# A change to a kernel

A Trainium2 kernel in raw Bass. Each change is traced through the code before it is run; then its result is given, and at the end why.

## The inputs

From the reference program:

~~~python
D_MODEL = 1024
BATCH = 1
SEQ = 1024
DEPTH = 2
DEC_BATCH = 8
DEC_SEQ = 1
PAST_LEN = 4096
PAGE_SIZE = 128
HEAD_DIM = 64
N_HEADS = 8
N_KV = 2
GQA_G = N_HEADS // N_KV
WINDOW = 128
BLK = WINDOW
ROPE_THETA = 10000.0
R_HEADS = 4
R_DK = 128
R_DV = 128
HGRN_CHUNK = 64
ATTN_W = N_HEADS * HEAD_DIM
KV_W = N_KV * HEAD_DIM
R_KW = R_HEADS * R_DK
R_VW = R_HEADS * R_DV
MIX_W = ATTN_W + R_VW
P_IN = ATTN_W + 2 * KV_W + 2 * R_KW + 2 * R_VW
N_MEM = 256
X_HEADS = 4
X_HEAD_DIM = D_MODEL // X_HEADS
D_FF = 2816
CONV_W = 3
EPS = 1e-6
kernel_name = 'hymba_swa_hgrn2_memxattn_convffn_step'
_drawn_inputs = setup_inputs
def setup_inputs(seed: int = 0) -> dict:
    key = jax.random.key(seed)
    ks = jax.random.split(key, 32)
    nrm = jax.random.normal
    f32 = jnp.float32
    w_buf = min(WINDOW, PAST_LEN)
    def gain(k, shape):
        return 1.0 + 0.05 * nrm(k, shape, f32)
    return {
        'x_prompt': nrm(ks[0], (BATCH, SEQ, D_MODEL), f32),
        'x_sample': nrm(ks[1], (DEC_BATCH, DEC_SEQ, D_MODEL), f32),
        'cache_win_k': nrm(ks[2], (DEPTH, DEC_BATCH, w_buf, N_KV, HEAD_DIM), f32),
        'cache_win_v': nrm(ks[3], (DEPTH, DEC_BATCH, w_buf, N_KV, HEAD_DIM), f32),
        'cache_mem_k': nrm(ks[4], (DEPTH, DEC_BATCH, N_MEM, X_HEADS, X_HEAD_DIM), f32),
        'cache_mem_v': nrm(ks[5], (DEPTH, DEC_BATCH, N_MEM, X_HEADS, X_HEAD_DIM), f32),
        'state_hgrn': 0.3 * nrm(ks[6], (DEPTH, DEC_BATCH, R_HEADS, R_DK, R_DV), f32),
        'cache_ffn_conv': nrm(ks[7], (DEPTH, DEC_BATCH, CONV_W - 1, 2 * D_FF), f32),
        'mem_prompt': nrm(ks[8], (BATCH, N_MEM, D_MODEL), f32),
        'w_in': nrm(ks[9], (DEPTH, D_MODEL, P_IN), f32) * D_MODEL ** -0.5,
        'w_o': nrm(ks[10], (DEPTH, MIX_W, D_MODEL), f32) * MIX_W ** -0.5,
        'attn_sinks': 0.5 * nrm(ks[11], (DEPTH, N_HEADS), f32),
        'lb_logits': 0.5 * nrm(ks[12], (DEPTH, R_KW), f32),
        'hgrn_norm': gain(ks[13], (DEPTH, R_VW)),
        'w_xq': nrm(ks[14], (DEPTH, D_MODEL, D_MODEL), f32) * D_MODEL ** -0.5,
        'w_xk': nrm(ks[15], (DEPTH, D_MODEL, D_MODEL), f32) * D_MODEL ** -0.5,
        'w_xv': nrm(ks[16], (DEPTH, D_MODEL, D_MODEL), f32) * D_MODEL ** -0.5,
        'w_xo': nrm(ks[17], (DEPTH, D_MODEL, D_MODEL), f32) * D_MODEL ** -0.5,
        'w_up': nrm(ks[18], (DEPTH, D_MODEL, 2 * D_FF), f32) * D_MODEL ** -0.5,
        'conv_w': nrm(ks[19], (DEPTH, CONV_W, 2 * D_FF), f32) * CONV_W ** -0.5,
        'conv_b': 0.02 * nrm(ks[20], (DEPTH, 2 * D_FF), f32),
        'w_down': nrm(ks[21], (DEPTH, D_FF, D_MODEL), f32) * D_FF ** -0.5,
        'g_pre_mix': gain(ks[22], (DEPTH, D_MODEL)),
        'g_post_mix': gain(ks[23], (DEPTH, D_MODEL)),
        'g_pre_x': gain(ks[24], (DEPTH, D_MODEL)),
        'g_post_x': gain(ks[25], (DEPTH, D_MODEL)),
        'g_mem': gain(ks[26], (DEPTH, D_MODEL)),
        'g_pre_ffn': gain(ks[27], (DEPTH, D_MODEL)),
        'g_post_ffn': gain(ks[28], (DEPTH, D_MODEL)),
    }
def setup_inputs(seed=0):
    import zlib
    import numpy as np
    out = dict(_drawn_inputs(seed))
    spreads = {}
    factors = {'attn_sinks': 5.726, 'conv_b': 2.79}
    for name, (base, spread) in spreads.items():
        noise = np.random.default_rng([zlib.crc32(name.encode()), seed]).standard_normal(out[name].shape)
        drawn = base * np.exp(spread * noise) if base else spread * noise
        out[name] = __import__('jax').numpy.asarray(drawn.astype(out[name].dtype))
    for name, factor in factors.items():
        out[name] = (out[name] * factor).astype(out[name].dtype)
    return out
~~~

## The kernel

This version passes the check below. Parts that the changes do not touch are left out, as marked.

~~~python
from contextlib import ExitStack
import numpy as np
import concourse.bass as bass
from concourse import mybir
F32 = mybir.dt.float32
F32R = mybir.dt.float32r
BF16 = mybir.dt.bfloat16
U8 = mybir.dt.uint8
ALU = mybir.AluOpType
ACT = mybir.ActivationFunctionType
AX = mybir.AxisListType
P = 128
D = 1024
SEQ = 1024
NS = 8
T = SEQ + NS
NCH = 3
CH = T // NCH
DEPTH = 2
KT = D // P
HD = 64
# ... lines 22 to 29 left out
NMEM = 256
XH = 4
DFF = 2816
FT = DFF // P
# ... lines 34 to 44 left out
S_FFN = S_XO + N_XO
# ... lines 46 to 49 left out
class Chain:
    def __init__(self, sem):
        self.sem, self.n, self.eng = sem, 0, None
    def __call__(self, ins):
        self.n += 1
        ins.then_inc(self.sem, 1)
        self.eng.wait_ge(self.sem, self.n)
def build_program(nc, io):
    ctx = ExitStack()
    with ctx:
# ... lines 60 to 66 left out
        def sem(name):
            passing.append(stage_sems.enter_context(nc.semaphore(name)))
            return passing[-1]
# ... lines 70 to 72 left out
        Y = sb("Y", [P, KT, T])
        w_raw = sb("w_raw", [P, 2, 1024])
        w_hi = sb("w_hi", [P, 2, 1024], F32R)
        w_lo = sb("w_lo", [P, 2, 1024], F32R)
# ... lines 77 to 80 left out
        ones = sb("ones", [P, P])
# ... lines 82 to 88 left out
        ps = ctx.enter_context(nc.psum_tensor("ps", [P, 8, 512], F32))
# ... lines 90 to 92 left out
        w_used = lasting_sem("w_used")
        act_c, dve_c, pe_c, pool_c = (Chain(lasting_sem(n)) for n in ("act_step", "dve_step", "pe_step", "pool_step"))
        done = {"raw": 0, "hi": 0, "lo": 0}
        def slab_source(l, n):
# ... lines 97 to 107 left out
            if n < S_MEM:
# ... lines 109 to 111 left out
                for g in range(2):
                    rows = w[256 * g:256 * g + 256, c0:c0 + P].rearrange("(j p) f -> p j f", p=HD)
# ... lines 114 to 125 left out
            kind, j = ffn_order[n - S_FFN]
# ... lines 127 to 144 left out
        def split_hi(eng, upto):
            for n in range(done["hi"], min(upto, N_SLABS)):
                eng.wait_ge(raw_loaded[n % 2], 48 * (n // 2 + 1))
                if n >= 2:
                    eng.wait_ge(w_used, n - 1)
                nc.scalar.activation(w_hi[:, n % 2, :], w_raw[:, n % 2, :], ACT.Copy).then_inc(hi_done, 1)
            done["hi"] = max(done["hi"], min(upto, N_SLABS))
# ... lines 152 to 157 left out
        def mm3(out, whi, wlo, mhi, mlo, start, stop):
            nc.tensor.matmul(out, whi, mhi, start=start, stop=False)
            nc.tensor.matmul(out, whi, mlo, start=False, stop=False)
            return nc.tensor.matmul(out, wlo, mhi, start=False, stop=stop)
        def project(pe, n, bank):
# ... lines 163 to 168 left out
            last.then_inc(w_used, 1)
# ... lines 170 to 190 left out
        with ExitStack() as ph:
            def tmp(name, shape, dt=F32):
                return ph.enter_context(nc.sbuf_tensor(name, shape, dt))
            rows = tmp("x_rows", [P, 3, D])
# ... lines 195 to 199 left out
            consts_in, rows_in, rows_done = sem("consts_in"), [sem(f"rows_in{i}") for i in range(3)], sem("rows_done")
            x_copied, lb_in, lb_ready, lb_sub, lb_exped = (sem(n) for n in (
# ... lines 202 to 205 left out
            with nc.Block() as block:
                @block.sync
                def _(sp):
# ... lines 209 to 212 left out
                    for i in range(n_tiles):
# ... lines 214 to 216 left out
                        sp.dma_start(rows[0:m, i % 3, :], src).then_inc(rows_in[i % 3], 16)
# ... lines 218 to 261 left out
        def stage_parameters(l):
            with ExitStack() as ph:
                grow = ph.enter_context(nc.sbuf_tensor("g_rows", [N_GROWS, P], F32))
                crow = ph.enter_context(nc.sbuf_tensor("c_rows", [2 * FT, 4, P], F32))
                g_in, c_in, gc_ready = sem("g_in"), sem("c_in"), sem("gc_ready")
# ... lines 267 to 298 left out
        def stage_norm(name, l, post, pre, next_slab):
            with ExitStack() as ph:
# ... lines 301 to 303 left out
                sq_ready, mean_ready, rt_ready, rt_used, x_ready, hh_ready = (
                    sem(f"{name}_{s}") for s in ("sq", "mean", "root", "rt_used", "x", "hh"))
# ... lines 306 to 310 left out
                with nc.Block() as block:
# ... lines 312 to 318 left out
                    def _(act):
                        def square(i):
                            kind, c = runs[i]
# ... lines 322 to 365 left out
                    def _(dve):
# ... lines 367 to 385 left out
                        def scale(i, c):
                            dve.wait_ge(rt_ready, i + 1)
                            nc.vector.reciprocal(rs[:, CH * c:CH * c + CH], rt[:, i % 2, :]).then_inc(rt_used, 1)
# ... lines 389 to 397 left out
        def stage_qkv(l, q, kT, v):
            with ExitStack() as ph:
                def tmp(name, shape, dt=F32):
                    return ph.enter_context(nc.sbuf_tensor(name, shape, dt))
# ... lines 402 to 405 left out
                qkv_out, sw_used, tables_in, w_rows, rows_copied, win_out = (sem(n) for n in (
                    "qkv_out", "sw_used", "tables_in", "w_rows", "rows_copied", "win_out"))
                swapped = [sem(f"swapped{i}") for i in range(2)]
                S0 = S_QKV
                order = [0, 1, 2, 3, 4]
                with nc.Block() as block:
                    @block.sync
                    def _(sp):
                        sp.dma_start(cos[:], io["c_cos"]).then_inc(tables_in, 16)
                        sp.dma_start(sin[:], io["c_sin"]).then_inc(tables_in, 16)
                        for i in range(N_QKV):
                            load_slabs(sp, l, S0 + 2 + i)
                            if i < 5:
# ... lines 419 to 421 left out
                                for b in range(4):
                                    a = b ^ 1
                                    sp.dma_start(sw[32 * b:32 * b + 32, i % 2, :],
                                                 Y[32 * a:32 * a + 32, i, :]).then_inc(swapped[i % 2], 16)
# ... lines 426 to 435 left out
                    def _(act):
                        split_hi(act, S0 + N_QKV)
                        act.wait_ge(w_rows, 1)
                        nc.scalar.activation(kw[:], ps[:, 6, 0:P], ACT.Copy).then_inc(rows_copied, 1)
                        nc.scalar.activation(ks[:], ps[0:NS, 6, P:2 * P], ACT.Copy).then_inc(rows_copied, 1)
                        nc.scalar.activation(vs[:], ps[0:NS, 6, 2 * P:3 * P], ACT.Copy).then_inc(rows_copied, 1)
# ... lines 442 to 453 left out
                    def _(dve):
                        dve_c.eng = dve
                        def evacuate(i):
                            dve.wait_ge(w_used, S0 + i + 1)
# ... lines 458 to 460 left out
                        def rope(i):
# ... lines 462 to 465 left out
                            nc.vector.tensor_tensor(out, Y[:, i, :], sw[:, i % 2, :], ALU.add).then_inc(sw_used, 1)
# ... lines 467 to 472 left out
        def attention_blocks(name, groups, scale, bufs, masked, next_load, score_mms, pv_mms, evacuate_out):
            S, PT, small = bufs
            sc_ready, sc_used, neg_ready, exp_ready, p_ready, turned, pt_ready, pv_done, o_used = (
                sem(f"{name}_{s}") for s in ("scores", "scores_used", "negmax", "exp", "probs", "turned", "turned_copied",
# ... lines 477 to 484 left out
            with nc.Block() as block:
# ... lines 486 to 489 left out
                def _(pe):
# ... lines 491 to 495 left out
                    def turn(g):
# ... lines 497 to 503 left out
                        last.then_inc(turned, 1)
# ... lines 505 to 518 left out
                def _(dve):
                    dve_c.eng = dve
                    def before(g):
                        dve.wait_ge(sc_ready, g + 1)
                        if g >= 2:
                            dve.wait_ge(turned, g - 1)
# ... lines 525 to 561 left out
                def _(act):
# ... lines 563 to 572 left out
                    def copy(g):
                        act.wait_ge(turned, g + 1)
# ... lines 575 to 577 left out
                        nc.scalar.activation(PT[:, g % 2, :].rearrange("p (a q) -> p a q", a=2)[:, h0:h1, :],
                                             ps[:, 4 + h0:4 + h1, :], ACT.Copy).then_inc(pt_ready, 1)
# ... lines 580 to 589 left out
        def stage_window(l, q, kT, v):
            with ExitStack() as ph:
                def tmp(name, shape, dt=F32):
                    return ph.enter_context(nc.sbuf_tensor(name, shape, dt))
                vtok = tmp("v_rows", [P, NB, P])
                S = tmp("win_scores", [P, 2, 1024])
                PT = tmp("win_probsT", [P, 2, 1024])
# ... lines 597 to 599 left out
                v_turned, v_copied, sinks_in, v_out = sem("v_turned"), sem("v_copied"), sem("sinks_in"), sem("v_out")
                with nc.Block() as block:
# ... lines 602 to 618 left out
                    def _(act):
                        act.wait_ge(v_turned, 1)
                        nc.scalar.activation(vtok[:].rearrange("p (a b) d -> p a (b d)", a=2), ps[:, 0:2, :],
                                             ACT.Copy).then_inc(v_copied, 1)
                groups = [([1] if g < NKV else [0, 1]) for g in range(NB * NKV)]
                def score_mms(g, sv):
                    b, kv = divmod(g, NKV)
                    rows = slice(HD * kv, HD * kv + HD)
# ... lines 627 to 655 left out
                sT = PT[:, 1, 0:64]
                prow = PT[0:64, 1, 128:128 + P + 1]
                prod = PT[:, 1, 320:352]
                pT = PT[:, 1, 384:448]
# ... lines 660 to 662 left out
                kv_in, kc_turned, kc_copied, sT_ready, sT_copied, rows_ready, neg_s, exp_s, p_s, pT_ready, pT_copied, o_s, prod_s \
                    = (sem(f"ws_{n}") for n in ("kv_in", "kc_turned", "kc_copied", "sT", "sT_copied", "rows", "neg", "exp",
                                                "p", "pT", "pT_copied", "o", "prod"))
                with nc.Block() as block:
# ... lines 667 to 673 left out
                    def _(pe):
# ... lines 675 to 687 left out
                        last.then_inc(sT_ready, 1)
# ... lines 689 to 694 left out
                        last.then_inc(rows_ready, 1)
                        pe.wait_ge(p_s, 1)
                        nc.tensor.transpose(ps[:, 7, 0:64], prow[:, 0:P], ident[0:64, 0:64])
                        nc.tensor.matmul(ps[:, 0, 0:64], ones[0:64, :], dg, start=True, stop=True).then_inc(pT_ready, 1)
                        pe.wait_ge(pT_copied, 1)
# ... lines 700 to 717 left out
                    def _(dve):
# ... lines 719 to 721 left out
                        dve.wait_ge(sT_ready, 1)
                        nc.vector.tensor_copy(sT.rearrange("p (k c) -> p k c", k=NKV), ps[:, 2:4, 0:32]).then_inc(sT_copied, 1)
                        dve.wait_ge(rows_ready, 1)
# ... lines 725 to 738 left out
                        dve.wait_ge(pT_ready, 1)
                        nc.vector.tensor_copy(pT, ps[:, 7, 0:64]).then_inc(pT_copied, 1)
# ... lines 741 to 748 left out
        def stage_hgrn(l):
            with ExitStack() as ph:
                def tmp(name, shape, dt=F32):
                    return ph.enter_context(nc.sbuf_tensor(name, shape, dt))
# ... lines 753 to 764 left out
                s = {n: sem(f"hg_{n}") for n in names_}
                half_bank = ps[:, 6:8, :]
                for r in range(RH):
                    n0 = S_HGRN + 4 * r
                    with nc.Block() as block:
# ... lines 770 to 795 left out
                        def _(dve):
                            dve_c.eng = dve
                            for i, dst in enumerate((Q, K, V, Gt)):
                                dve.wait_ge(w_used, n0 + i + 1)
# ... lines 800 to 808 left out
                    with nc.Block() as block:
# ... lines 810 to 821 left out
                        def _(pe):
# ... lines 823 to 875 left out
                            nc.tensor.matmul(ps[:, 4, 0:NS], ones[:], bl[:], start=True, stop=True).then_inc(s["mean"], 1)
                        @block.scalar
                        def _(act):
                            act_c.eng = act
                            act.wait_ge(s["vt"], r + 1)
                            nc.scalar.activation(vtok[:].rearrange("p (a c) -> p a c", a=2), ps[:, 0:2, :], ACT.Copy)\
                                .then_inc(s["vt_copied"], 1)
                            for lv in range(1, LEVELS + 1):
                                act.wait_ge(s["e"], LEVELS * r + lv)
                                nc.scalar.activation(E[:], E[:], ACT.Exp).then_inc(s["exp"], 1)
# ... lines 886 to 891 left out
                            nc.scalar.activation(ktok[:].rearrange("p (a c) -> p a c", a=2), ps[:, 2:4, :], ACT.Copy)\
# ... lines 893 to 905 left out
                        def _(dve):
                            dve_c.eng = dve
                            dve_c(nc.vector.tensor_tensor_scan(B[:, 0:SEQ], restart[:], B[:, 0:SEQ], 0.0, ALU.mult, ALU.add))
                            def level_sources(lv):
                                hf = 1 << (lv - 1)
                                bv = B[:, 0:SEQ].rearrange("p (n h) -> p n h", h=2 * hf)
                                mid = bv[:, :, hf - 1:hf].to_broadcast([P, SEQ // (2 * hf), hf])
                                ev = E[:].rearrange("p (n h) -> p n h", h=2 * hf)
                                nc.vector.tensor_tensor(ev[:, :, 0:hf], mid, bv[:, :, 0:hf], ALU.subtract)
                                nc.vector.tensor_tensor(ev[:, :, hf:2 * hf], bv[:, :, hf:2 * hf], mid, ALU.subtract)\
                                    .then_inc(s["e"], 1)
                            for lv in range(LEVELS + 1):
                                i = (LEVELS + 1) * r + lv
                                if lv:
                                    hf = 1 << (lv - 1)
                                    level_sources(lv)
                                    dve.wait_ge(s["exp"], LEVELS * r + lv)
                                    if lv >= 2:
                                        dve.wait_ge(s["lvl"], i)
                                    def halves(t, k):
                                        return t.rearrange("p (n h) -> p n h", h=2 * hf)[:, :, hf * k:hf * k + hf]
# ... lines 927 to 982 left out
                            y = Y[:, 4 + r, :]
# ... lines 984 to 989 left out
        def stage_project(name, l, n0, count, split_first, scaled):
            out, hi_ready, lo_ready = sem(f"{name}_out"), sem(f"{name}_hi"), sem(f"{name}_lo")
            with nc.Block() as block:
# ... lines 993 to 1007 left out
                def _(act):
                    if split_first:
                        for k in range(KT):
                            nc.scalar.activation(hh[:, k, :], Y[:, k, :], ACT.Copy).then_inc(hi_ready, 1)
                    for i in range(count):
                        split_hi(act, min(n0 + i + 2, n0 + count))
                        if not scaled:
                            act.wait_ge(w_used, n0 + i + 1)
                            nc.scalar.activation(tokens3(Y[:, i, :]), ps[:, 3 * (i % 2):3 * (i % 2) + 3, 0:CH],
                                                 ACT.Copy).then_inc(out, 1)
                @block.vector
                def _(dve):
                    if split_first:
                        for k in range(KT):
                            dve.wait_ge(hi_ready, k + 1)
                            nc.vector.tensor_tensor(hl[:, k, :], Y[:, k, :], hh[:, k, :].bitcast(F32), ALU.subtract)\
                                .then_inc(lo_ready, 1)
                    if scaled:
                        for i in range(count):
                            dve.wait_ge(w_used, n0 + i + 1)
                            nc.vector.tensor_tensor(tokens3(Y[:, i, :]), ps[:, 3 * (i % 2):3 * (i % 2) + 3, 0:CH],
                                                    tokens3(rs[:]), ALU.mult).then_inc(out, 1)
        def stage_memory(l, mkT, mv):
            with ExitStack() as ph:
                def tmp(name, shape, dt=F32):
                    return ph.enter_context(nc.sbuf_tensor(name, shape, dt))
                mem = tmp("mem_rows", [P, 2, D])
                mh, ml = tmp("mem_hi", [P, KT, NMEM], F32R), tmp("mem_lo", [P, KT, NMEM], F32R)
                mstat = tmp("mem_stat", [P, 3, 2])
                mem_in, turned, m_hi, m_lo, m_sq, m_root, m_rs, kv_copied, k_turned, mem_out, k_acc, v_acc = (
                    sem(f"mem_{n}") for n in ("in", "turned", "hi", "lo", "sq", "root", "rs", "kv_copied", "k_turned", "out",
                                              "k", "v"))
                with nc.Block() as block:
# ... lines 1041 to 1053 left out
                    def _(pe):
# ... lines 1055 to 1059 left out
                        last.then_inc(turned, 1)
                        pe.wait_ge(m_lo, KT)
                        for n in range(S_MEM, S_XQ):
# ... lines 1063 to 1066 left out
                            for a in range(2):
                                for h in range(2):
# ... lines 1069 to 1072 left out
                                    w1, w2 = w_hi[:, n % 2, sl], w_lo[:, n % 2, sl]
# ... lines 1074 to 1076 left out
                            last.then_inc(w_used, 1)
# ... lines 1078 to 1082 left out
                        last.then_inc(k_turned, 1)
                    @block.scalar
                    def _(act):
# ... lines 1086 to 1091 left out
                        act.wait_ge(turned, 1)
                        for k in range(KT):
                            nc.scalar.activation(mh[:, k, :], ps[:, k // 2, 256 * (k % 2):256 * (k % 2) + 256], ACT.Copy,
                                                 scale=gT[:, G_MEM + k:G_MEM + k + 1]).then_inc(m_hi, 1)
                        for which in range(2):
                            for k in range(KT):
                                n = S_MEM + KT * which + k
                                split_hi(act, min(n + 2, S_XQ))
                            act.wait_ge(w_used, S_MEM + KT * which + KT)
                            act.wait_ge(m_rs, 1)
                            dst = mv if which else mem
                            for a in range(2):
                                b = 4 - 4 * which + 2 * a
                                nc.scalar.activation(dst[:, a, :].rearrange("p (h c) -> p h c", h=2), ps[:, b:b + 2, :], ACT.Copy,
                                                     scale=mstat[:, 2, a:a + 1]).then_inc(kv_copied, 1)
                        act.wait_ge(k_turned, 1)
                        nc.scalar.activation(mkT[:].rearrange("p (b k) t -> p b (k t)", k=2), ps[:, 4:8, :], ACT.Copy)
# ... lines 1109 to 1120 left out
        def stage_cross(l, mkT, mv):
            with ExitStack() as ph:
                S = ph.enter_context(nc.sbuf_tensor("x_scores", [P, 2, 1024], F32))
                PT = ph.enter_context(nc.sbuf_tensor("x_probsT", [P, 2, 1024], F32))
                small = ph.enter_context(nc.sbuf_tensor("x_small", [P, 2, 8, 4], F32))
                x_hi = sem("x_hi")
                def score_mms(g, sv):
                    for h in range(XH):
                        for d in range(2):
                            last = nc.tensor.matmul(sv[:, h, :], Y[:, 2 * h + d, P * g:P * g + P], mkT[:, 2 * h + d, :],
# ... lines 1131 to 1141 left out
                def evacuate_out(who, eng, g, pv_done, o_used):
                    src = ps[:, 6:8, :].rearrange("p b (k q) -> p b k q", k=4)
                    hi = hh[:, :, P * g:P * g + P].rearrange("p (b k) q -> p b k q", b=2)
                    lo = hl[:, :, P * g:P * g + P].rearrange("p (b k) q -> p b k q", b=2)
                    if who == "act":
                        eng.wait_ge(pv_done, g + 1)
                        for b in range(2):
                            nc.scalar.activation(hi[:, b], src[:, b], ACT.Copy).then_inc(x_hi, 1)
                    else:
                        eng.wait_ge(x_hi, 2 * g + 2)
                        dve_c(nc.vector.tensor_tensor(lo[:, 0], src[:, 0], hi[:, 0].bitcast(F32), ALU.subtract))
                        nc.vector.tensor_tensor(lo[:, 1], src[:, 1], hi[:, 1].bitcast(F32), ALU.subtract).then_inc(o_used, 1)
# ... lines 1154 to 1174 stand in the diff
                    def _(sp):
                        for i in range(2 * NS):
                            which, b = divmod(i, NS)
                            last = i - RING
                            if 0 <= last < NS:
                                sp.wait_ge(k_turned, 2 * (last + 1))
                            elif last >= NS:
# ... lines 1182 to 1209 stand in the diff
                        last.then_inc(rows_ready, 1)
                        pe.wait_ge(p_r, 1)
                        for a in range(2):
                            last = nc.tensor.transpose(ps[:, 6, 32 * a:32 * a + 32], rows[:, P * a:P * a + P], ident[0:32, 0:32])
                        last.then_inc(pT_ready, 1)
                        pe.wait_ge(pT_copied, 1)
                        for b in range(NS):
                            i = NS + b
                            pe.wait_ge(kv_in[i % RING], 16 * (i // RING + 1))
                            for k in range(KT):
                                for a in range(2):
                                    c = NS * (k // 2) + b
                                    last = nc.tensor.matmul(ps[:, 7, NS * k + b:NS * k + b + 1], kv[:, i % RING, a, P * k:P * k + P],
                                                            pT[:, a, c:c + 1], start=(a == 0), stop=(a == 1))
                            last.then_inc(v_done, 1)
                    @block.scalar
                    def _(act):
# ... lines 1227 to 1239 stand in the diff
                        act.wait_ge(v_done, NS)
                        nc.scalar.activation(hh[:, :, SEQ:T], ps[:, 7, 0:64].rearrange("p (k b) -> p k b", b=NS), ACT.Copy)\
                            .then_inc(hi_r, 1)
                    @block.vector
                    def _(dve):
# ... lines 1245 to 1250 stand in the diff
                        dve.wait_ge(rows_ready, 1)
                        dve_c(nc.vector.tensor_copy(rows[:], ps[0:32, 5, 0:NMEM]))
                        dve_c(nc.vector.tensor_reduce(st[:, 0:1], rows[:], AX.X, ALU.max))
                        nc.vector.tensor_scalar(st[:, 1:2], st[:, 0:1], -1.0, None, ALU.mult).then_inc(neg_r, 1)
                        dve.wait_ge(exp_r, 1)
                        dve_c(nc.vector.reciprocal(st[:, 3:4], st[:, 2:3]))
                        nc.vector.tensor_scalar(rows[:], rows[:], st[:, 3:4], None, ALU.mult).then_inc(p_r, 1)
                        dve.wait_ge(pT_ready, 1)
                        nc.vector.tensor_copy(pT[:].rearrange("p a c -> p (a c)"), ps[:, 6, 0:64]).then_inc(pT_copied, 1)
                        dve.wait_ge(hi_r, 1)
                        dve_c(nc.vector.tensor_tensor(hl[:, :, SEQ:T], ps[:, 7, 0:64].rearrange("p (k b) -> p k b", b=NS),
                                                      hh[:, :, SEQ:T].bitcast(F32), ALU.subtract))
        def stage_ffn(l):
            with ExitStack() as ph:
                cache = ph.enter_context(nc.sbuf_tensor("f_cache", [P, 2 * FT, 2 * NS], F32))
                tail = ph.enter_context(nc.sbuf_tensor("f_tail", [P, 2 * FT, 2 + NS], F32))
                cin, cturn, ckept = sem("fc_in"), sem("fc_turned"), sem("fc_kept")
                with ExitStack() as ph2:
                    crows = ph2.enter_context(nc.sbuf_tensor("f_cache_rows", [2 * NS, DFF], F32))
                    with nc.Block() as block:
# ... lines 1271 to 1280 left out
                        def _(pe):
                            for h in range(2):
                                pe.wait_ge(cin, 16 * (h + 1))
                                for j in range(FT):
# ... lines 1285 to 1288 left out
                        def _(dve):
                            dve_c.eng = dve
                            for h in range(2):
                                dve.wait_ge(cturn, h + 1)
                                dve_c(nc.vector.tensor_copy(cache[:, FT * h:FT * h + FT, :].rearrange("p k c -> p (k c)"),
                                                            ps[:, h, 0:16 * FT]))
                work = ph.enter_context(ExitStack())
                def tmp(name, shape, dt=F32):
                    return work.enter_context(nc.sbuf_tensor(name, shape, dt))
                U = tmp("f_u", [P, 2, 2 + T])
                C = tmp("f_c", [P, 2, T])
# ... lines 1300 to 1305 stand in the diff
                with nc.Block() as block:
                    @block.sync
                    def _(sp):
                        load_slabs(sp, l, N_SLABS)
                    @block.gpsimd
                    def _(pool):
                        split_lo(pool, N_SLABS)
                    @block.tensor
                    def _(pe):
                        def down(j):
# ... lines 1316 to 1336 stand in the diff
                        down(FT - 1)
                    @block.scalar
                    def _(act):
# ... lines 1340 to 1353 stand in the diff
                            nc.scalar.activation(gh[:, j % 2, :], C[:, 1, :], ACT.Copy).then_inc(f_gh, 1)
                        split_hi(act, N_SLABS)
                    @block.vector
                    def _(dve):
                        dve_c.eng = dve
                        for h in range(2):
                            dve_c(nc.vector.memset(U[:, h, 0:2], 0.0))
                        ca = cache[:].rearrange("p k (b t) -> p k t b", t=2)
                        def up(j, h):
                            n = first_slab["ab"[h], j]
                            col = FT * h + j
                            dve.wait_ge(w_used, n + 1)
                            nc.vector.tensor_tensor(tokens3(U[:, h, 2:2 + T]), ps[:, 3 * h:3 * h + 3, 0:CH], tokens3(rs[:]),
                                                    ALU.mult).then_inc(f_up, 1)
                            dve.wait_ge(f_up, 2 * j + h + 1)
# ... lines 1369 to 1371 left out
                            for t in range(2):
                                w = cT[:, t, col:col + 1]
                                dve_c(nc.vector.scalar_tensor_tensor(c[:, 0:SEQ], U[:, h, t:t + SEQ], w, c[:, 0:SEQ],
                                                                     ALU.mult, ALU.add))
                                dve_c(nc.vector.scalar_tensor_tensor(c[:, SEQ:T], ca[:, col, t, :], w, c[:, SEQ:T],
                                                                     ALU.mult, ALU.add))
                            dve.sem_inc(f_conv, 1)
                        def gate(j):
                            dve.wait_ge(f_silu, j + 1)
                            nc.vector.tensor_tensor(C[:, 1, :], C[:, 0, :], C[:, 1, :], ALU.mult).then_inc(f_g, 1)
                            dve.wait_ge(f_gh, j + 1)
                            if j >= 2:
                                dve.wait_ge(f_down, 24 * (j - 1))
                            nc.vector.tensor_tensor(gl[:, j % 2, :], C[:, 1, :], gh[:, j % 2, :].bitcast(F32),
                                                    ALU.subtract).then_inc(f_gl, 1)
                        def add(j):
                            for f in range(KT):
# ... lines 1389 to 1395 stand in the diff
                                        nc.vector.tensor_tensor(y, y, b, ALU.add).then_inc(f_y, 1)
                        for j in range(FT):
                            up(j, 0)
                            if j:
                                add(j - 1)
                            up(j, 1)
                            gate(j)
                        add(FT - 1)
                        dve.wait_ge(f_y, 24 * FT)
                work.close()
                with ExitStack() as ph2:
                    trow = ph2.enter_context(nc.sbuf_tensor("f_tail_rows", [2 + NS, 2, 2048], F32))
                    t_turn, t_copy, t_out = sem("ft_turned"), sem("ft_copied"), sem("ft_out")
                    with nc.Block() as block:
                        n_round = 3
                        def tiles(i):
                            return range(16 * i, min(16 * i + 16, 2 * FT))
# ... lines 1413 to 1422 left out
                        def _(act):
                            for i in range(n_round):
# ... lines 1425 to 1428 left out
                                nc.scalar.activation(trow[:, i % 2, 0:512 * nb].rearrange("p (b c) -> p b c", b=nb),
                                                     ps[0:2 + NS, 4 * (i % 2):4 * (i % 2) + nb, :], ACT.Copy).then_inc(t_copy, 1)
# ... lines 1431 to 1440 left out
        with nc.Fori(0, DEPTH) as l:
# ... lines 1442 to 1452 left out
            with ExitStack() as cross:
                mkT = cross.enter_context(nc.sbuf_tensor("mkT", [P, KT, NMEM], F32))
# ... lines 1455 to 1466 left out
        with ExitStack() as ph:
            yrow = ph.enter_context(nc.sbuf_tensor("y_rows", [P, 2, D], F32))
            y_turned, y_copied, y_out = sem("y_turned"), sem("y_copied"), sem("y_out")
            with nc.Block() as block:
# ... lines 1471 to 1481 left out
                def _(act):
                    for i in range(n_tiles):
# ... lines 1484 to 1488 left out
                        nc.scalar.activation(yrow[0:m, i % 2, :].rearrange("p (b c) -> p b c", b=2), ps[0:m, b:b + 2, :],
                                             ACT.Copy).then_inc(y_copied, 1)
# ... lines 1491 to 1498 left out
def constants():
# ... lines 1500 to 1505 left out
    for lv in range(1, LEVELS + 1):
        hf = 1 << (lv - 1)
        lvl[:, lv - 1] = (s // (2 * hf) == t // (2 * hf)) & (s % (2 * hf) < hf) & (t % (2 * hf) >= hf)
# ... lines 1509 to 1522 left out
_OUTS = [("y_prompt", (1, SEQ, D)), ("y_sample", (NS, 1, D)),
         ("win_k_prompt", (DEPTH, 1, WINDOW, NKV, HD)), ("win_v_prompt", (DEPTH, 1, WINDOW, NKV, HD)),
         ("win_k_sample", (DEPTH, NS, 1, NKV, HD)), ("win_v_sample", (DEPTH, NS, 1, NKV, HD)),
         ("mem_k_prompt", (DEPTH, 1, NMEM, XH, 256)), ("mem_v_prompt", (DEPTH, 1, NMEM, XH, 256)),
         ("hgrn_prompt", (DEPTH, 1, RH, P, P)), ("hgrn_sample", (DEPTH, NS, RH, P, P)),
         ("conv_prompt", (DEPTH, 1, 2, 2 * DFF)), ("conv_sample", (DEPTH, NS, 2, 2 * DFF))]
def kernel(**inputs):
# ... lines 1530 to 1533 left out
    for name, a in [(n, inputs[n]) for n in _INS] + list(constants().items()):
        a = np.ascontiguousarray(a)
        arrays[f"in_{name}"] = a
        io[name] = nc.dram_tensor(f"in_{name}", a.shape, mybir.dt.from_np(a.dtype), kind="ExternalInput").ap()
    for name, shape in _OUTS:
        io[name] = nc.dram_tensor(f"out_{name}", shape, F32, kind="ExternalOutput").ap()
# ... lines 1540 to 1542 left out
~~~

## The check

Each version is built for the chip and then run in the instruction-level simulator with its race detector on. The run must end, and the outputs must be finite and agree with the reference within bounds. A version can fail by a data race, a semaphore race, a deadlock, NaN or inf, wrong values, a read of memory that it has not written, or a refusal by the build. The simulator fills memory that was never written with NaN and refuses most reads of bytes that still belong to an earlier tile.

## Change 1, to the kernel above

~~~diff
--- before.py
+++ after.py
@@ -1154,21 +1154,22 @@
                 attention_blocks("x", [[0, 1]] * NB, 256 ** -0.5, (S, PT, small), None, lambda sp: None,
                                  score_mms, pv_mms, evacuate_out)
         def stage_cross_samples(l):
-            RING = 4
+            RING = 3
             with ExitStack() as ph:
                 def tmp(name, shape, dt=F32):
                     return ph.enter_context(nc.sbuf_tensor(name, shape, dt))
                 kv = tmp("xs_cache", [P, RING, 2, D])
-                cT_ = tmp("xs_keysT", [P, KT, NMEM])
+                cT_ = tmp("xs_keysT", [P, 2, KT, NMEM])
                 qs = tmp("xs_q", [P, KT, NS])
                 sT = tmp("xs_scoresT", [P, 2, 32])
                 rows = tmp("xs_rows", [32, NMEM])
                 pT = tmp("xs_probsT", [P, 2, 32])
                 st = tmp("xs_stat", [32, 4])
                 kv_in = [sem(f"xs_in{i}") for i in range(RING)]
+                k_copied = [sem("xs_copied0"), sem("xs_copied1")]
                 q_ready = sem("xs_q_ready")
-                k_turned, k_copied, s_done, sT_ready, rows_ready, neg_r, exp_r, p_r, pT_ready, pT_copied, v_done, hi_r = (
-                    sem(f"xs_{n}") for n in ("turned", "copied", "scored", "sT", "rows", "neg", "exp", "p", "pT", "pT_copied",
+                k_turned, s_done, sT_ready, rows_ready, neg_r, exp_r, p_r, pT_ready, pT_copied, v_done, hi_r = (
+                    sem(f"xs_{n}") for n in ("turned", "scored", "sT", "rows", "neg", "exp", "p", "pT", "pT_copied",
                                              "v_done", "hi"))
                 with nc.Block() as block:
                     @block.sync
@@ -1182,28 +1183,33 @@
                                 sp.wait_ge(v_done, last + 1 - NS)
                             src = io[("cache_mem_k", "cache_mem_v")[which]][l, b].rearrange("(a p) h d -> p a (h d)", p=P)
                             sp.dma_start(kv[:, i % RING], src).then_inc(kv_in[i % RING], 16)
+                    def score(pe, b):
+                        pe.wait_ge(q_ready, 1)
+                        for hf in range(2):
+                            pe.wait_ge(k_copied[hf], b + 1)
+                        for a in range(2):
+                            for h in range(XH):
+                                for d in range(2):
+                                    last = nc.tensor.matmul(ps[:, 4, 32 * a + NS * h + b:32 * a + NS * h + b + 1],
+                                                            cT_[:, b % 2, 2 * h + d, P * a:P * a + P], qs[:, 2 * h + d, b:b + 1],
+                                                            start=(d == 0), stop=(d == 1))
+                        last.then_inc(s_done, 1)
                     @block.tensor
                     def _(pe):
                         for b in range(NS):
                             pe.wait_ge(kv_in[b % RING], 16 * (b // RING + 1))
                             for hf in range(2):
                                 if b:
-                                    pe.wait_ge(k_copied, 2 * (b - 1) + hf + 1)
+                                    pe.wait_ge(k_copied[hf], b)
                                 for k in range(4 * hf, 4 * hf + 4):
                                     for a in range(2):
                                         last = nc.tensor.transpose(
                                             ps[:, k // 2, 256 * (k % 2) + P * a:256 * (k % 2) + P * a + P],
                                             kv[:, b % RING, a, P * k:P * k + P], ident[:])
                                 last.then_inc(k_turned, 1)
-                            pe.wait_ge(k_copied, 2 * b + 2)
-                            pe.wait_ge(q_ready, 1)
-                            for a in range(2):
-                                for h in range(XH):
-                                    for d in range(2):
-                                        last = nc.tensor.matmul(ps[:, 4, 32 * a + NS * h + b:32 * a + NS * h + b + 1],
-                                                                cT_[:, 2 * h + d, P * a:P * a + P], qs[:, 2 * h + d, b:b + 1],
-                                                                start=(d == 0), stop=(d == 1))
-                            last.then_inc(s_done, 1)
+                            if b:
+                                score(pe, b - 1)
+                        score(pe, NS - 1)
                         pe.wait_ge(sT_ready, 1)
                         for a in range(2):
                             last = nc.tensor.transpose(ps[0:32, 5, P * a:P * a + P], sT[:, a, :], ident[:])
@@ -1227,13 +1233,10 @@
                         act_c.eng = act
                         for b in range(NS):
                             act.wait_ge(k_turned, 2 * b + 1)
-                            if b:
-                                act.wait_ge(s_done, b)
-                            nc.scalar.activation(cT_[:, 0:4, :].rearrange("p (b k) t -> p b (k t)", k=2), ps[:, 0:2, :], ACT.Copy)\
-                                .then_inc(k_copied, 1)
-                            act.wait_ge(k_turned, 2 * b + 2)
-                            nc.scalar.activation(cT_[:, 4:8, :].rearrange("p (b k) t -> p b (k t)", k=2), ps[:, 2:4, :], ACT.Copy)\
-                                .then_inc(k_copied, 1)
+                            if b >= 2:
+                                act.wait_ge(s_done, b - 1)
+                            nc.scalar.activation(cT_[:, b % 2, 0:4, :].rearrange("p (b k) t -> p b (k t)", k=2), ps[:, 0:2, :],
+                                                 ACT.Copy).then_inc(k_copied[0], 1)
                         act.wait_ge(neg_r, 1)
                         act_c(nc.scalar.activation(rows[:], rows[:], ACT.Exp, bias=st[:, 1:2], accum_out=st[:, 2:3]))
                         act.sem_inc(exp_r, 1)
@@ -1245,6 +1248,12 @@
                         dve_c.eng = dve
                         dve_c(nc.vector.tensor_copy(qs[:], Y[:, :, SEQ:T]))
                         dve.sem_inc(q_ready, 1)
+                        for b in range(NS):
+                            dve.wait_ge(k_turned, 2 * b + 2)
+                            if b >= 2:
+                                dve.wait_ge(s_done, b - 1)
+                            nc.vector.tensor_copy(cT_[:, b % 2, 4:8, :].rearrange("p (b k) t -> p b (k t)", k=2), ps[:, 2:4, :])\
+                                .then_inc(k_copied[1], 1)
                         dve.wait_ge(s_done, NS)
                         nc.vector.tensor_scalar(sT[:].rearrange("p a c -> p (a c)"), ps[:, 4, 0:64], 256 ** -0.5, None, ALU.mult)\
                             .then_inc(sT_ready, 1)
@@ -1300,6 +1309,7 @@
                 gh, gl = tmp("f_ghi", [P, 2, T], F32R), tmp("f_glo", [P, 2, T], F32R)
                 f_up, f_c0, f_conv, f_silu, f_g, f_gh, f_gl, f_down, f_y = (
                     sem(f"f_{n}") for n in ("up", "c0", "conv", "silu", "g", "gh", "gl", "down", "y"))
+                DOWN_BANKS = (6, 7, 0, 1, 2)
                 first_slab = {}
                 for n, key in enumerate(ffn_order):
                     first_slab[key] = S_FFN + n
@@ -1316,21 +1326,25 @@
                             n = first_slab["d", j]
                             pe.wait_ge(lo_done, n + 1)
                             pe.wait_ge(f_gl, j + 1)
+                            pe.wait_ge(f_up, 2 * min(j + 1, FT - 1) + 1)
                             s = n % 2
                             for f in range(KT):
                                 for c in range(NCH):
-                                    m = 24 * j + NCH * f + c
-                                    if m >= 2:
-                                        pe.wait_ge(f_y, m - 1)
-                                    last = mm3(ps[:, 6 + m % 2, 0:CH], w_hi[:, s, P * f:P * f + P], w_lo[:, s, P * f:P * f + P],
+                                    i = NCH * f + c
+                                    m = 24 * j + i
+                                    if m >= 5:
+                                        pe.wait_ge(f_y, m - 4 if i >= 5 else 24 * j)
+                                    last = mm3(ps[:, DOWN_BANKS[i % 5], 0:CH], w_hi[:, s, P * f:P * f + P], w_lo[:, s, P * f:P * f + P],
                                                gh[:, j % 2, CH * c:CH * c + CH], gl[:, j % 2, CH * c:CH * c + CH], True, True)
                                     last.then_inc(f_down, 1)
-                            nc.tensor.matmul(ps[0:1, 0, 508:509], ones[:, 0:1], ones[:, 0:1], start=True, stop=True)\
+                            nc.tensor.matmul(ps[0:1, 2, 508:509], ones[:, 0:1], ones[:, 0:1], start=True, stop=True)\
                                 .then_inc(w_used, 1)
                         for j in range(FT):
                             for h, kind in enumerate("ab"):
                                 if j:
                                     pe.wait_ge(f_up, 2 * (j - 1) + h + 1)
+                                    if j >= 2:
+                                        pe.wait_ge(f_y, 24 * (j - 1))
                                 project(pe, first_slab[kind, j], 3 * h)
                             if j:
                                 down(j - 1)
@@ -1340,14 +1354,13 @@
                         act_c.eng = act
                         for j in range(FT):
                             for h, kind in enumerate("ab"):
-                                split_hi(act, first_slab[kind, j] + 2)
+                                split_hi(act, first_slab[kind, j] + 2 + h)
                                 act.wait_ge(f_up, 2 * j + h + 1)
                                 if j:
                                     act.wait_ge(f_gl, j)
                                 col = FT * h + j
                                 nc.scalar.activation(C[:, h, :], U[:, h, 2:2 + T], ACT.Identity, bias=cT[:, 3, col:col + 1],
                                                      scale=cT[:, 2, col:col + 1]).then_inc(f_c0, 1)
-                            split_hi(act, first_slab["b", j] + 3)
                             act.wait_ge(f_conv, 2 * j + 1)
                             nc.scalar.activation(C[:, 0, :], C[:, 0, :], ACT.Silu).then_inc(f_silu, 1)
                             act.wait_ge(f_g, j + 1)
@@ -1389,7 +1402,7 @@
                                 for c in range(NCH):
                                     m = 24 * j + NCH * f + c
                                     dve.wait_ge(f_down, m + 1)
-                                    y, b = Y[:, f, CH * c:CH * c + CH], ps[:, 6 + m % 2, 0:CH]
+                                    y, b = Y[:, f, CH * c:CH * c + CH], ps[:, DOWN_BANKS[(NCH * f + c) % 5], 0:CH]
                                     if j == 0:
                                         nc.vector.tensor_copy(y, b).then_inc(f_y, 1)
                                     else:
~~~

### Trace

1. The hunks, in order.
- Hunk 1: `RING` 4 to 3; `cT_` becomes [P, 2, KT, NMEM]; `k_copied` becomes two semaphores.
- Hunk 2: scoring moves into `score(pe, b)`, run one trip late, reading `cT_[:, b % 2]`, writing bank 4; transposes wait on `k_copied[hf]`.
- Hunk 3: ScalarE copies only banks 0:2, waiting `s_done >= b - 1`.
- Hunk 4: VectorE copies banks 2:4 into `cT_[:, b % 2, 4:8, :]`.
- Hunk 5: `DOWN_BANKS = (6, 7, 0, 1, 2)`.
- Hunk 6: `down(j)` uses five banks, new waits on `f_up` and `f_y`; the one-element matmul moves from bank 0 to bank 2; `project` gains an `f_y` wait.
- Hunk 7: `split_hi` reach becomes `+ 2 + h`; the `+ 3` call after the h loop goes.
- Hunk 8: `add` reads `DOWN_BANKS[(NCH * f + c) % 5]`.

2. Space. `kv` drops one slot, 2·1024·4 = 8192 bytes per partition. `cT_` gains 8·256·4 = 8192 bytes. The net is zero. One semaphore is added; the full count cannot be formed from the printed lines.

3. The ring with RING = 3. For DMA i, `last = i - 3`. i = 3 reuses slot 0 and waits `k_turned >= 2`, both halves of sample 0. i = 8 (slot 2, last = 5) waits 12. i = 10 (slot 1, last = 7) waits 16. i = 11 (slot 2, last = 8) waits `v_done >= 1`, the reader of i = 8. i = 15 (slot 0) waits `v_done >= 5`, the reader of i = 12. TensorE waits `16 * (i // 3 + 1)`: i = 8 gives 48 (loads 2, 5, 8), i = 15 gives 96 (six loads). One load per semaphore is in flight at a time, so the counts are exact.

4. Can transposes overwrite banks 0..3 before the copy? Trip b, half hf writes banks 2hf, 2hf+1 after `k_copied[hf] >= b`, the copy of sample b-1. Each semaphore has one incrementing engine, once per sample. ScalarE reads banks 0:2 after `k_turned >= 2b+1`, VectorE banks 2:4 after `2b+2`. The engines share no bank, and scoring writes bank 4.

5. Can a copy overwrite the `cT_` slot still being scored? Slot b % 2 was last read by `score(b-2)`, which raises `s_done` to b-1; both copiers wait for that when b >= 2. At b = 2: `s_done >= 1` comes from `score(0)`, issued after trip 1's transposes. At b = 7: `>= 6` from `score(5)`. `score(b)` waits both `k_copied >= b+1`, so both halves are written before the read. No cycle: copy b needs `score(b-2)`, earlier on TensorE than trip b. `s_done` ends at 8 = NS. VectorE may read PSUM, with one fp32 input. The d = 0, 1 pair stays adjacent, and `start=True` clears bits, not data, so earlier columns of bank 4 survive.

6. TensorE order in the FFN: project a0, b0, a1, b1, down(0), a2, b2, down(1), and so on. a uses banks 0..2, b banks 3..5. Can `down(j)` write banks 0..2 before `up(j+1, 0)` has read them? Its increment number is 2(j+1)+1, and the wait is `2 * min(j + 1, FT - 1) + 1`: j = 0 gives 3, j = 20 gives 43, j = 21 gives 43. `up(j+1, 0)` precedes `add(j)` on VectorE and needs only `w_used` of a(j+1), issued earlier, so the wait can be met.

7. Bank reuse inside `down(j)`. For i >= 5, product i reuses the bank of i-5, index m-5, freed at `f_y >= m - 4`. This matches the wait. For i < 5 and j >= 1 the wait is `f_y >= 24j`, all of `add(j-1)`. For j = 0, i < 5, banks 6, 7 are fresh and 0..2 are covered by step 6. `add` uses the same index formula, so it reads what was written.

8. Can `project` a(j) overwrite banks 0..2 while `add(j-2)` reads them? `down(j-2)` precedes it; the wait `f_y >= 24 * (j - 1)` covers all of `add(j-2)`: 24 at j = 2, 480 at j = 21. `add(j-2)` follows `up(j-1, 0)` and needs only `down(j-2)`. That closes the overwrite without a cycle.

9. The one-element matmul in bank 2, partition 0, column 508. Which VectorE reads can overlap it? Banks for i = 19..23 are 2, 6, 7, 0, 1. Product i = 23 waits `f_y >= m - 4 = 24j + 19`, which covers reads i = 0..18 only. The read of i = 19 raises `f_y` to 24j + 20, and that read is `ps[:, 2, 0:CH]`. No wait for 24j + 20 stands before the one-element matmul. The read of i = 19 is released by `f_down >= 24j + 20`, raised four products earlier.

10. Timing of that pair. VectorE runs in order: it finishes i = 18, raises `f_y` to 24j + 19, then starts i = 19 on bank 2. The same increment releases TensorE's product 23 and then the write to bank 2. The two paths leave one event and do not rejoin before both accesses. Columns 0:344 and 508 differ, but the Trainium skill's page "PSUM — Partial Sum Buffer" states that two engines on one bank and 32-partition quadrant collide even at disjoint columns. Partition 0 lies in quadrant 0, which the read covers. In the old code bank 0 had been read by `up(j+1, 0)`, which precedes `add(j)` and so was covered by the `f_y` waits. The missing order is present from j = 0, on every trip.

11. `split_hi` reach. Lines building `ffn_order` are left out, so slab numbers cannot be run from printed lines. What is printed: the h = 1 call now reaches `first_slab["b", j] + 3`, the same bound as the removed call, issued before the b Identity activation instead of after it. Each slab n waits `w_used >= n - 1`. The verdict does not rest on this hunk. `split_hi` keeps its own `w_used` and `raw_loaded` waits wherever it is called, so the `w_hi` slots stay guarded.

12. Weighing. The cross-sample stage closes through steps 3 to 5, and the five-bank rotation through steps 6 to 8. The open fault is step 9: TensorE's write to bank 2 is unordered against VectorE's read of bank 2 at i = 19, first met in `down(0)` of layer 0. It follows from the printed waits on every schedule. A hang from hunk 7 is only possible and not shown by printed lines. The forecast is a PSUM bank conflict reported as a data race.

Verdict before the run: it fails with a data race (chance of passing: 14 in 100).

### Result

The version failed with a data race.

~~~text
PsumBankConflict: PSUM bank conflict (core 0): PE WRITE(ps) and the earlier DVE READ(ps) both use PSUM bank 2, partitions 0-31, and nothing orders them: the earlier instruction is DVE instruction #762 and engine PE is only synchronized with DVE instructions through #761.
Prior Instruction I-16564 : DVE TensorCopy wait:S[f_down]>=20 out=[dt.float32@Y_set+6536:[[8256, 128], [1, 344]]] in=[dt.float32@ps_set+1024:[[4096, 128], [1, 344]]]  update:S[f_y]++1
Current Instruction I-10957 :  PE Matmult out=[dt.float32@ps_set+1532:[[4096, 1], [1, 1]]] in=[dt.float32@ones_set:[[128, 128], [1, 1]], dt.float32@ones_set:[[128, 128], [1, 1]]] start_tensor_calc=True stop_tensor_calc=True tile_size=(128, 32) tile_position=(0, 0)  update:S[w_used]++1
~~~

## Trying a fix

Step 9 found this. The PE WRITE is `ps[0:1, 2, 508:509]`; the DVE READ, #762, is product 19 of `down(0)`, released by `f_down>=20`. PE is ordered only through #761, product 18. Waiting for `24 * j + 20` is needed if the one-element matmul stays, because every other bank also has unread results.

~~~diff
--- before.py
+++ after.py
@@ -1338,4 +1338,5 @@
                                                gh[:, j % 2, CH * c:CH * c + CH], gl[:, j % 2, CH * c:CH * c + CH], True, True)
                                     last.then_inc(f_down, 1)
+                            pe.wait_ge(f_y, 24 * j + 20)
                             nc.tensor.matmul(ps[0:1, 2, 508:509], ones[:, 0:1], ones[:, 0:1], start=True, stop=True)\
                                 .then_inc(w_used, 1)
~~~

The read of product 19 raises `f_y` to 24j + 20, so the new wait orders it before the write. `up(j+1, 0)` precedes `add(j)`, and product 19 has already been issued, so the wait can be met. The next VectorE read of bank 2 follows a later TensorE signal. No space or semaphore is added. The remaining risk is a second fault later in the FFN, perhaps from the earlier `split_hi` call, whose slab order is not printed. Chance of passing: 90 in 100.

The patched version passed the check.

The run confirms the order that `pe.wait_ge(f_y, 24 * j + 20)` supplies; the patched version was not run on a chip. The patch cures the fault and keeps all hunks, none tested alone. It gives up releasing the down slab before read 19 ends. Product 23's wait could be raised instead. "every other bank also has unread results" fails at j = 21: `up(21, 1)` has read banks 3 to 5.

## Why change 1 failed

The deciding rule is in the Trainium skill's page "PSUM — Partial Sum Buffer": accesses of two engines must be ordered per bank and 32-partition quadrant, even at disjoint columns. The original matmul used bank 0, which `add` never read, after the read in `up` was already ordered. A chip is harmed too if the accesses overlap: that page reports a collision error and wrong read data.

The trace in hindsight. Steps 9 and 10 decided it and hold: after product 23 TensorE was ordered behind reads 0 to 18 of that trip, one short of what bank 2 needs.

Step 2 is false in one sentence: it says one semaphore is added, but `k_copied` goes from one semaphore to two while `kv_in` goes from four to three with `RING`, so the count is unchanged.

Step 11 rested on the left-out `ffn_order` and said so. Step 7's "banks 6, 7 are fresh" and step 2's full semaphore count also depend on left-out lines. The patched version keeps the new `split_hi` reach, the split `k_copied` and the other cross-sample changes. In the simulator its pass settles the possible hang of step 12 and supports the conclusions of steps 3 to 8.

To carry over. When a change widens a rotation of PSUM banks or moves a matmul that exists only to raise a semaphore, find the last reads of its bank and 32-partition quadrant by other engines and check that the waits TensorE has passed cover them. A different column of the same bank and quadrant gives no protection.
